# A change to a kernel

A Trainium2 kernel in raw Bass. Each change is traced through the code before it is run; then its result is given, and at the end why.

## The inputs

From the reference program:

~~~python
D_MODEL = 1024
BATCH = 1
SEQ = 512
DEPTH = 2
GRID_W = 64
CTX_LEN = 256
EPS = 1e-6
LRU_WIDTH = D_MODEL // 2
LRU_BLOCKS = 8
LRU_BLOCK_W = LRU_WIDTH // LRU_BLOCKS
LRU_C = 8.0
CONV_W = 4
CONV_LEFT = 2
ATT_HEADS = 4
ATT_DH = 64
ATT_DV = 2 * ATT_DH
ATT_QK_W = ATT_HEADS * 2 * ATT_DH
ATT_WIDTH = ATT_HEADS * ATT_DV
Q_BLOCK = 128
ROPE_BASE = 10000.0
EVEN_IN = 2 * LRU_WIDTH + 2 * ATT_QK_W + ATT_WIDTH
EVEN_MIX = LRU_WIDTH + ATT_WIDTH
S5_GROUP = 16
S5_GROUPS = D_MODEL // S5_GROUP
S5_STATE = 64
S5_CHUNK = 128
N_EXPERTS = 64
TOP_K = 6
D_EXPERT = 256
ROUTED_SCALE = 2.5
MOE_BLOCK = 128
kernel_name = 'hybrid_rglru_diffattn_s5_moe_prefix_dit'
~~~

The reference program's inputs, by name, type and shape:

~~~text
x: float32 [1, 512, 1024]
c: float32 [1, 1024]
ctx: float32 [1, 256, 1024]
c_ctx: float32 [1024]
mod_w: float32 [2, 1024, 6144]
mod_b: float32 [2, 6144]
norm1_g: float32 [2, 1024]
norm2_g: float32 [2, 1024]
ar_w_in: float32 [1, 1024, 2560]
ar_w_out: float32 [1, 1024, 1024]
lru_conv_w: float32 [1, 4, 512]
lru_conv_b: float32 [1, 512]
lru_lam: float32 [1, 2, 512]
lru_r_w: float32 [1, 2, 8, 64, 64]
lru_r_b: float32 [1, 2, 512]
lru_i_w: float32 [1, 2, 8, 64, 64]
lru_i_b: float32 [1, 2, 512]
attn_q_g: float32 [1, 64]
attn_k_g: float32 [1, 64]
attn_lam_q1: float32 [1, 64]
attn_lam_k1: float32 [1, 64]
attn_lam_q2: float32 [1, 64]
attn_lam_k2: float32 [1, 64]
attn_subln_g: float32 [1, 128]
s5_a_re: float32 [1, 2, 64, 64]
s5_a_im: float32 [1, 2, 64, 64]
s5_log_step: float32 [1, 2, 64, 64]
s5_b_re: float32 [1, 2, 64, 64, 16]
s5_b_im: float32 [1, 2, 64, 64, 16]
s5_c_re: float32 [1, 2, 64, 16, 64]
s5_c_im: float32 [1, 2, 64, 16, 64]
s5_d: float32 [1, 1024]
s5_glu_w: float32 [1, 1024, 2048]
s5_glu_b: float32 [1, 2048]
router_w: float32 [2, 1024, 64]
router_bias: float32 [2, 64]
exp_w_gate: float32 [2, 64, 1024, 256]
exp_w_up: float32 [2, 64, 1024, 256]
exp_w_down: float32 [2, 64, 256, 1024]
sh_w_gate: float32 [2, 1024, 256]
sh_w_up: float32 [2, 1024, 256]
sh_w_down: float32 [2, 256, 1024]
~~~

## The kernel

This version passes the check below. Parts that the changes do not touch are left out, as marked.

~~~python
import math
from contextlib import ExitStack
import numpy as np
import concourse.bass as bass
from concourse import mybir
F32, BF16, I32, U32 = mybir.dt.float32, mybir.dt.bfloat16, mybir.dt.int32, mybir.dt.uint32
ALU = mybir.AluOpType
ACT = mybir.ActivationFunctionType
AX = mybir.AxisListType
P = 128
D = 1024
KD = D // P
FE = 256
EPS = 1e-6
# ... lines 15 to 23 left out
        self.eng, self.sem, self.n = eng, sem, 0
# ... lines 25 to 27 left out
    def wait(self):
        self.eng.wait_ge(self.sem, self.n)
# ... lines 30 to 38 left out
LAT, CTX = 512, 256
NTOK = LAT + CTX
NL, NT0 = LAT // P, NTOK // P
LRU, LF = 512, 4
DH, DV, NH = 64, 128, 4
# ... lines 44 to 50 stand in the diff
            return ctx.enter_context(nc.sbuf_tensor(f"{name}_a", shape, dt))
        def sem(name):
            return nc.alloc_semaphore(f"{name}_a")
        hT = sb("hT", [P, KD, NTOK])
# ... lines 55 to 61 stand in the diff
        xa = sb("xa", [P, 2, XPAD])
        xc = sb("xc", [P, LF, XPAD])
        gate = sb("gate", [P, LF, NTOK])
        hs = sb("hs", [P, LF, NTOK])
        RIAT = sb("RIAT", [P, 4, 2, NTOK])
        R, I, A, T = (RIAT[:, j] for j in range(4))
# ... lines 68 to 79 stand in the diff
        sp1 = sb("sp1", [P, LF, 2])
# ... lines 81 to 93 left out
        oss = sb("oss", [P, NT0, NH])
# ... lines 95 to 105 stand in the diff
                 "lam_sum lam_exp chain achain")
        S = {n: sem(n) for n in names.split()}
# ... lines 108 to 120 left out
            return sum(len(key_groups(v)) for v in range(u + 1))
# ... lines 122 to 133 stand in the diff
            sp.dma_start(pv[7:9, :], io['lru_r_b'][0]).then_inc(rows_in, 16)
            sp.dma_start(pv[9:11, :], io['lru_i_b'][0]).then_inc(rows_in, 16)
            w = io['ar_w_in'][0].rearrange("(p k) n -> p k n", k=KD)
            for c, col in enumerate(CHUNKS):
# ... lines 138 to 140 left out
                if c == 0:
                    sp.wait_ge(bd_zero, 1)
                    for ri, name in enumerate(('lru_r_w', 'lru_i_w')):
                        for half in range(2):
                            for d in range(2):
                                src = io[name][0, d].rearrange("(f two) a e -> two a f e", two=2)[half]
# ... lines 147 to 157 left out
            sp.wait_ge(S['tm_mm'], 3 * NT0)
            sp.dma_start(w_out, io['ar_w_out'][0].rearrange("(k p) n -> p k n", p=P)).then_inc(wout_in, 16)
# ... lines 160 to 183 stand in the diff
                for s, a, b in ((0, 0, LAT), (1, LAT, NTOK)):
                    act.activation(hT[:, k, a:b], pair[:, a:b], ACT.Identity, bias=modc[:, s, 0, k:k + 1],
# ... lines 186 to 190 left out
            for f in range(LF):
                act.wait_ge(S['xa_mm'], f + 1)
# ... lines 193 to 206 stand in the diff
                for j in range(2):
                    for ri, dst in enumerate((R, I)):
# ... lines 209 to 213 left out
                        act.activation(dst[:, j, :], bank(lru_bank(n), NTOK), ACT.Sigmoid,
                                       bias=pcol[:, f, 7 + 2 * ri + d:8 + 2 * ri + d]).then_inc(S['sig_done'], 1)
# ... lines 216 to 274 left out
            for t in range(NT0):
                act.wait_ge(S['oT_mm'], t + 1)
                act.activation(ybT[:, :, t * P:(t + 1) * P], bank(4 + t % 3).rearrange("p (h n) -> p h n", n=P),
                               ACT.Copy).then_inc(S['oT_done'], 1)
# ... lines 279 to 295 stand in the diff
                for s, a, b in ((0, 0, LAT), (1, LAT, NTOK)):
                    dve.tensor_scalar(hT[:, k, a:b], pair[:, a:b], modc[:, s, 1, k:k + 1], modc[:, s, 0, k:k + 1],
                                      ALU.mult, ALU.add).then_inc(S['hT_dve'], 1)
            dve.wait_ge(S['pcol_mm'], 1)
            dve.tensor_copy(pcol[:], bank(4, LF * 11).rearrange("p (f v) -> p f v", v=11)).then_inc(S['pcol_done'], 1)
# ... lines 301 to 470 left out
                done(dve.tensor_tensor(x[:, t, :], x[:, t, :], tmp, ALU.add))
# ... lines 472 to 481 stand in the diff
                    last = pe.transpose(bank(2 * (k % 2), P, t * P), QK[:, t, :].rearrange("p (c k) -> p k c", k=KD)[:, k, :],
                                        ident[:])
# ... lines 484 to 645 left out
    ctx = ExitStack()
    with nc.cleanup_on_exit(), ctx:
        def sb(name, shape, dt=F32):
            return ctx.enter_context(nc.sbuf_tensor(f"{name}_l{layer}", shape, dt))
# ... lines 650 to 653 left out
        ident = sb("ident", [P, P])
# ... lines 655 to 664 left out
    ctx = ExitStack()
    with nc.cleanup_on_exit(), ctx:
        def sb(name, shape, dt=F32):
            return ctx.enter_context(nc.sbuf_tensor(f"{name}_r{layer}", shape, dt))
        def ps(name, shape):
            return ctx.enter_context(nc.psum_tensor(f"{name}_r{layer}", shape, F32))
        def sem(name):
            return nc.alloc_semaphore(f"{name}_r{layer}")
# ... lines 673 to 678 left out
        ss = sb("ss", [P, NT])
# ... lines 680 to 702 left out
        prior = sb("prior", [P, NE])
# ... lines 704 to 721 left out
        sq_done = sem("sq_done")
        var_done = sem("var_done")
# ... lines 724 to 745 left out
        chain = sem("chain")
# ... lines 747 to 1003 left out
def moe_loop(nc, io, st, layer, n_tok, rank, pick_rhs, iota_slot, table, ident, row_base):
    NT = n_tok // P
    NE = io['exp_w_gate'].shape[1]
    H = P // 2
# ... lines 1008 to 1014 left out
    ctx = ExitStack()
    with nc.cleanup_on_exit(), ctx:
        def sb(name, shape, dt=F32):
            return ctx.enter_context(nc.sbuf_tensor(f"{name}_m{layer}", shape, dt))
        def ps(name, shape):
            return ctx.enter_context(nc.psum_tensor(f"{name}_m{layer}", shape, F32))
        def sem(name):
            return nc.alloc_semaphore(f"{name}_m{layer}")
# ... lines 1023 to 1047 left out
        S = [{n: sem(f"{n}_{s}") for n in
              ("onehot_done gate_sum id_sum idx_mm idx_done pool_go xT_mm xT_done gu_mm silu_done hid_done hidT_mm hidT_done y_mm y_done").split()}
             for s in "wn"]
# ... lines 1051 to 1341 left out
def moe_combine(nc, io, st, layer, n_tok, ctx_tiles):
# ... lines 1343 to 1345 left out
    ctx = ExitStack()
    with nc.cleanup_on_exit(), ctx:
        def sem(name):
            return nc.alloc_semaphore(f"{name}_c{layer}")
        acc, acc1 = (ctx.enter_context(nc.sbuf_tensor(f"acc{k}_c{layer}", [P, NT, D], F32)) for k in range(2))
# ... lines 1351 to 1377 left out
SG, SI, SP_, SL = 64, 16, 64, 8
NQ = SL + 1
GB = 8
TWO_PI = 2.0 * math.pi
PI_PARTS = (6.28125, float(np.float32(TWO_PI - 6.28125)),
# ... lines 1383 to 1390 stand in the diff
            return ctx.enter_context(nc.sbuf_tensor(f"{name}_p", shape, dt))
# ... lines 1392 to 1402 stand in the diff
        par = sb("par", [P, 3, SG])
        v = sb("v", [P, 16, SG])
# ... lines 1405 to 1411 stand in the diff
        L8 = sb("L8", [P, 2, 2, SG])
# ... lines 1413 to 1418 stand in the diff
        KT = [sb(f"KT{b}", [P, 15 * SI]) for b in range(2)]
        acc = [ctx.enter_context(nc.psum_tensor(f"acc{b}_p", [P, 512], F32)) for b in range(3)]
        pR = ctx.enter_context(nc.psum_tensor("pR_p", [P, 1024], F32))
# ... lines 1422 to 1444 stand in the diff
            sp.dma_start(craw[:, 1, :], io['c_ctx'].rearrange("(p k) -> p k", k=KD)).then_inc(S['c_in'], 16)
# ... lines 1446 to 1480 stand in the diff
            act.activation(minus[:], ident[:], ACT.Copy, scale=-1.0).then_inc(S['minus_done'], 1)
# ... lines 1482 to 1485 left out
            for kind, n in ORDER:
# ... lines 1487 to 1494 left out
                if kind == 'chunk':
                    act.wait_ge(S['mm'], n + 1)
                    if n >= 3:
                        act.wait_ge(row_out[n % 3], 64 * (n // 3))
# ... lines 1499 to 1508 stand in the diff
                act.dma_start(io['s5_w'][:, n], Wt[n % 2][:].rearrange("p a g k i -> p (a g k i)")).then_inc(w_out[n % 2], 16)
                for half in range(2):
# ... lines 1511 to 1519 left out
                    for g in range(4):
                        act.activation(KT[half][32 * g:32 * g + SI, :], pK[32 * g:32 * g + SI, 0:15 * SI], ACT.Copy).then_inc(S['kt_done'], 1)
                    act.wait_ge(S['rt_done'], at + 1)
# ... lines 1523 to 1541 stand in the diff
                act.wait_ge(kt_out[b], 16 * NB)
        @block.vector
        def _(dve):
            done = Counter(dve, S['chain'])
# ... lines 1546 to 1551 stand in the diff
            re, im, step = par[:, 0], par[:, 1], v[:, 0]
# ... lines 1553 to 1609 left out
            dve.wait_ge(S['b_in'], 64)
# ... lines 1611 to 1624 stand in the diff
                mine, other = slice(64 * d, 64 * d + 64), slice(64 - 64 * d, P - 64 * d)
                dve.tensor_copy(Bd[d][mine], Bb[mine]).then_inc(S['bd_done'], 1)
# ... lines 1627 to 1630 left out
            dve.sem_inc(S['pw_done'], 1)
# ... lines 1632 to 1635 left out
            dve.sem_inc(S['pw_done'], 1)
            dve.wait_ge(S['d_in'], 16)
            dve.wait_ge(S['id1'], 1)
            dve.tensor_tensor(Dd[:], Dd[:], ident[:, 0:SI].rearrange("p (o i) -> p o i", o=1).to_broadcast([P, SG, SI]),
                              ALU.mult).then_inc(S['dd_done'], 1)
# ... lines 1641 to 1650 stand in the diff
                    return Pw[:, part, :, g].rearrange("p k (g o) -> p g k o", o=1).to_broadcast([P, GB, NQ, SI])
# ... lines 1652 to 1658 left out
                dve.tensor_tensor(flat[0], flat[0], mflat[0], ALU.subtract).then_inc(S['w_done'], 1)
# ... lines 1660 to 1667 stand in the diff
            pe.wait_ge(S['a_in'], 48)
# ... lines 1669 to 1672 left out
            for kind, n in ORDER:
                if (kind, n) == ('chunk', 2):
                    pe.wait_ge(S['cc_in'], 64)
                    pe.wait_ge(S['par_done'], 1)
                    for part, dst in enumerate((pR, pK)):
                        for t in range(8):
# ... lines 1679 to 1692 stand in the diff
                    at = 2 * n + half
# ... lines 1694 to 1713 left out
                    for d, k0, c0 in ((1, 1, 0), (0, 0, 7 * SI)):
                        for part in range(2):
                            for g in range(4):
                                last = pe.matmul(pK[32 * g:32 * g + SI, c0:c0 + SL * SI], Bd[d][:, part, n * GB + 4 * half + g, :],
                                                 Wt[h][:, part, 4 * half + g, k0:k0 + SL, :].rearrange("p k i -> p (k i)"),
                                                 start=(d == 1 and part == 0), stop=(d == 0 and part == 1),
                                                 skip_group_check=True)
# ... lines 1721 to 1724 left out
                    last.then_inc(S['kt_mm'], 1)
# ... lines 1726 to 1732 stand in the diff
        def sb(name, shape, dt=F32):
            return ctx.enter_context(nc.sbuf_tensor(f"{name}_s", shape, dt))
        def sem(name):
            return nc.alloc_semaphore(f"{name}_s")
        XS = sb("XS", [P, SL * D])
# ... lines 1738 to 1741 left out
        U = UV[:, 0:NCK * SG].rearrange("p (g c) -> p g c", c=NCK)
        VH = UV[:, NCK * SG:].rearrange("p (n a g) -> p n a g", a=2, g=SG)
        vrep = UV[0:SG, NCK * SG:NCK * SG + 5 * SL * SI].rearrange("p (v s j) -> p v s j", v=5, s=SL)
        glu = UV[:, 0:KD * 2 * D].rearrange("p (k n) -> p k n", k=KD)
        ZU = sb("ZU", [P, 2, SG * NCL])
        Xn = ZU[0:NCK].rearrange("p a n -> p (a n)").rearrange("p (g t j) -> p g t j", t=SL, j=SI)
        Z = ZU[:, 0].rearrange("p (b n) -> p b n", n=512)
        zT = ZU[:, 1].rearrange("p (k n) -> p k n", k=KD)
        Rb = [sb(f"Rb{b}", [P, 4, 2, P]) for b in range(3)]
# ... lines 1751 to 1756 left out
        ss = sb("ss", [NCK, SL])
# ... lines 1758 to 1776 stand in the diff
                sp.dma_start(X[:, 2 * j:2 * j + 2, :], xin.rearrange("(c t) d -> c t d", t=SL)[:, 2 * j:2 * j + 2, :])\
                  .then_inc(x_in[j], 16)
            for s in range(2):
                sp.dma_start(vec[:, 2 * s:2 * s + 2], io['modrow'][1, s, 0:2 * D].rearrange("(a g j) -> g a j", a=2, j=SI)).then_inc(S['vec_in'], 16)
# ... lines 1781 to 1791 stand in the diff
                                 xin[0:LAT].rearrange("(c t) d -> t c d", t=SL)[2 * m + hh]).then_inc(S['xres_in'], 16)
# ... lines 1793 to 1798 left out
            for b in range(2, NB):
                sp.wait_ge(S['o_mm'], b - 1)
                sp.dma_start(Wb[b % 2][:].rearrange("p a g k i -> p (a g k i)"), io['s5_w'][:, b]).then_inc(w_in[b % 2], 16)
                if b == 5:
                    sp.wait_ge(S['t_mm'], NB)
# ... lines 1804 to 1809 stand in the diff
        def _(pool):
            pool.memset(ident[:], 0.0).then_inc(S['id0'], 1)
            pool.wait_ge(S['id0'], 1)
            pool.affine_select(out=ident[:], in_=ident[:], compare_op=ALU.not_equal, fill=1.0, base=0,
# ... lines 1814 to 1819 stand in the diff
                for s in range(SL):
# ... lines 1821 to 1824 left out
        def _(act):
            for s in range(SL):
# ... lines 1827 to 1830 left out
                act.activation(UV[0:NCK, 0:D], X[:, s, :], ACT.Square,
                               accum_out=ss[:, s:s + 1]).then_inc(S['sq_done'], 1)
            act.wait_ge(S['var_done'], 1)
            act.activation(ss[:], ss[:], ACT.Sqrt).then_inc(S['sd_done'], 1)
            for hb in range(NHB):
                act.wait_ge(S['v_mm'], hb + 1)
                src = ps[0:64, (hb % 4) * 1024:(hb % 4 + 1) * 1024].rearrange("p (g e) -> p g e", g=4)[:, :, 0:2 * NCK]\
# ... lines 1838 to 1845 left out
            def gelu(b):
                act.wait_ge(S['o_mm'], b + 1)
                act.activation(Z[:, b, :].rearrange("p (t q i) -> p q t i", t=SL, q=4),
                               ps[:, b * 512:(b + 1) * 512].rearrange("p (q t i) -> p q t i", q=4, t=SL), ACT.Gelu_apprx_tanh).then_inc(S['z_done'], 1)
# ... lines 1850 to 1855 stand in the diff
            for b in range(NB):
# ... lines 1857 to 1861 left out
            turned(NB - 1)
# ... lines 1863 to 1868 stand in the diff
# ... lines 1869 to 1951 left out
# ... lines 1952 to 1957 stand in the diff
# ... lines 1958 to 1966 left out
                dve.tensor_tensor(b, gat, gb[:, D + n * 512:D + (n + 1) * 512], ALU.add).then_inc(S['sg_pre'], 1)
                done(dve.tensor_tensor(a, val, gb[:, c], ALU.add))
                done.wait()
                dve.sem_inc(S['out_used'], 1)
# ... lines 1971 to 1978 left out
        def _(pe):
# ... lines 1980 to 2008 left out
# ... lines 2009 to 2021 stand in the diff
# ... lines 2022 to 2030 left out
            def turn(b):
                pe.wait_ge(S['z_done'], b + 1)
                rows = Z[:, b, :].rearrange("p (t e) -> p t e", t=SL)
# ... lines 2034 to 2059 left out
def program(nc, io, out):
    def dram(name, shape, dt=F32):
# ... lines 2062 to 2069 stand in the diff
        io['s5_l8'] = dram('s5_l8', (P, 4 * SG))
# ... lines 2071 to 2074 left out
        def x_mid(t):
            return [(slice(0, P), io['x_mid'][t * P:(t + 1) * P, :])]
# ... lines 2077 to 2087 stand in the diff
    import concourse.bacc as bacc
# ... lines 2089 to 2091 left out
    arrays, io = {}, {}
    for name, a in inputs.items():
        arrays[f"in_{name}"] = np.ascontiguousarray(a)
        io[name] = nc.dram_tensor(f"in_{name}", a.shape, F32, kind="ExternalInput").ap()
# ... lines 2096 to 2099 left out
~~~

## The check

Each version is built for the chip and then run in the instruction-level simulator with its race detector on. The run must end, and the outputs must be finite and agree with the reference within bounds. A version can fail by a data race, a semaphore race, a deadlock, NaN or inf, wrong values, a read of memory that it has not written, or a refusal by the build. The simulator fills memory that was never written with NaN and refuses most reads of bytes that still belong to an earlier tile.

## Change 1, to the kernel above

~~~diff
--- before.py
+++ after.py
@@ -44,7 +44,7 @@
 XLAT, XCTX = 0, LAT + 3
 XPAD = LAT + CTX + 6
 def mixer0(nc, io, st):
-    x = st['x']
+    x, QK, ident, modc = st['x'], st['rows'], st['ident'], st['modc']
     ctx = ExitStack()
     with nc.cleanup_on_exit(), ctx:
         def sb(name, shape, dt=F32):
@@ -55,7 +55,6 @@
         qT, kT = hT[:, 0:NH, :], hT[:, NH:2 * NH, :]
         W = sb("W", [P, 2, KD, 512])
         w_out = W[:].rearrange("p a k (two n) -> p (a k two n)", two=1).rearrange("p (k n) -> p k n", n=D)
-        QK = sb("QK", [P, NT0, D])
         o = QK[:, 0:3, :].rearrange("p t d -> p (t d)").rearrange("p (t h d) -> p t h d", h=NH, d=DV)
         ybT = QK[:, 3:6, :].rearrange("p t d -> p (t d)").rearrange("p (h n) -> p h n", n=NTOK)
         V = sb("V", [P, NT0, NH * DV])
@@ -68,12 +67,7 @@
         flatR = RIAT[:].rearrange("p a b n -> p (a b) n")
         prob = [[flatR[:, 2 * b + m, :] for m in range(2)] for b in range(2)]
         probT = [flatR[:, 4 + b, :] for b in range(2)]
-        sqt = RIAT[:, 3].rearrange("p b n -> p (b n)")
-        ident = sb("ident", [P, P])
         g1 = xc[:].rearrange("p f n -> p (f n)")[:, 0:2 * D].rearrange("p (s d) -> p s d", s=2)
-        modc = sb("modc", [P, 2, 2, KD])
-        gcol = sb("gcol", [P, KD])
-        ss = sb("ss", [P, NT0])
         pv = sb("pv", [11, LRU])
         pcol = sb("pcol", [P, LF, 11])
         decay = sb("decay", [P, LF, 2])
@@ -95,11 +89,10 @@
         ps = ctx.enter_context(nc.psum_tensor("ps_a", [P, 8 * 512], F32))
         def bank(b, n=512, at=0):
             return ps[:, b * 512 + at:b * 512 + at + n]
-        x_in = [sem(f"x_in{t}") for t in range(NT0)]
-        small_in, tables_in, rows_in, bd_zero, bd_in, g1_in, wout_in = (sem(n) for n in
-                                                             ("small_in", "tables_in", "rows_in", "bd_zero", "bd_in", "g1_in", "wout_in"))
+        tables_in, rows_in, bd_zero, bd_in, g1_in, wout_in = (sem(n) for n in
+                                                             ("tables_in", "rows_in", "bd_zero", "bd_in", "g1_in", "wout_in"))
         w_in = [sem(f"w_in{b}") for b in range(2)]
-        names = ("ident_done sq_done var_done sd_done hn_done hT_mm hT_act hT_dve pcol_mm pcol_done pads_done xa_mm "
+        names = ("hT_mm hT_act hT_dve pcol_mm pcol_done pads_done xa_mm "
                  "xa_done conv_done gate_mm gate_done lru_mm sig_done at_done b2_done sqrt_done tm_mm tm_done lru_done "
                  "tail_mm qss_done qsd_done rope_done qkT_mm qkT_act qkT_dve s_mm max_done exp_done p_done pT_mm pT_done "
                  "o_mm o_done oss_done osd_done on_done oT_mm oT_done y_mm y_used decay_e decay_l decay_done "
@@ -122,12 +115,6 @@
         attended = bank(7, DV)
         @block.sync
         def _(sp):
-            for t in range(NT0):
-                src = io['x'][0, t * P:(t + 1) * P, :] if t < NL else io['ctx'][0, (t - NL) * P:(t - NL + 1) * P, :]
-                sp.dma_start(x[:, t, :], src).then_inc(x_in[t], 16)
-            for s in range(2):
-                sp.dma_start(modc[:, s], io['modrow'][0, s, 0:2 * D].rearrange("(j p k) -> p j k", j=2, k=KD)).then_inc(small_in, 16)
-            sp.dma_start(gcol[:], io['norm1_g'][0].rearrange("(p k) -> p k", k=KD)).then_inc(small_in, 16)
             sp.dma_start(pv[0:4, :], io['lru_conv_w'][0]).then_inc(rows_in, 16)
             sp.dma_start(pv[4:5, :], io['lru_conv_b']).then_inc(rows_in, 16)
             sp.dma_start(pv[5:7, :], io['lru_lam'][0]).then_inc(rows_in, 16)
@@ -160,24 +147,12 @@
         @block.gpsimd
         def _(pool):
             pool.memset(bd[:], 0.0).then_inc(bd_zero, 1)
-            pool.memset(ident[:], 0.0).then_inc(S['pads_done'], 1)
             for b in range(2):
                 for at, n in ((0, 2), (LAT + 2, 3), (XPAD - 1, 1)):
                     pool.memset(xa[:, b, at:at + n], 0.0).then_inc(S['pads_done'], 1)
-            pool.wait_ge(S['pads_done'], 7)
-            pool.affine_select(out=ident[:], in_=ident[:], compare_op=ALU.not_equal, fill=1.0, base=0,
-                               pattern=[[-1, P]], channel_multiplier=1).then_inc(S['ident_done'], 1)
         @block.scalar
         def _(act):
             done = Counter(act, S['achain'])
-            for t in range(NT0):
-                act.wait_ge(x_in[t], 16)
-                if t:
-                    act.wait_ge(S['sq_done'], t)
-                act.activation(hs[:, 0:2, :].rearrange("p a n -> p (a n)")[:, 0:D], x[:, t, :], ACT.Square,
-                               accum_out=ss[:, t:t + 1]).then_inc(S['sq_done'], 1)
-            act.wait_ge(S['var_done'], 1)
-            act.activation(ss[:], ss[:], ACT.Sqrt).then_inc(S['sd_done'], 1)
             for k in range(1, KD, 2):
                 act.wait_ge(S['hT_mm'], k + 1)
                 pair = bank(2 * (k % 2), NTOK)
@@ -193,14 +168,12 @@
                 if f >= 2:
                     act.wait_ge(S['conv_done'], f - 1)
                 else:
-                    act.wait_ge(S['pads_done'], 7)
+                    act.wait_ge(S['pads_done'], 6)
                 pair = bank(4 + 2 * (f % 2), NTOK)
                 act.activation(xa[:, f % 2, 2:2 + LAT], pair[:, 0:LAT], ACT.Copy).then_inc(S['xa_done'], 1)
                 act.activation(xa[:, f % 2, LAT + 5:LAT + 5 + CTX], pair[:, LAT:NTOK], ACT.Copy).then_inc(S['xa_done'], 1)
             def gelu(f):
                 act.wait_ge(S['gate_mm'], f + 1)
-                if f == 0:
-                    act.wait_ge(S['hn_done'], NT0)
                 act.activation(gate[:, f, :], bank(4 + 2 * (f % 2), NTOK), ACT.Gelu_apprx_tanh).then_inc(S['gate_done'], 1)
             def lru(r):
                 d, fp = ROUNDS[r]
@@ -279,17 +252,6 @@
         @block.vector
         def _(dve):
             done = Counter(dve, S['chain'])
-            dve.wait_ge(small_in, 16 * 3)
-            for s in range(2):
-                done(dve.scalar_tensor_tensor(out=modc[:, s, 1, :], in0=modc[:, s, 1, :], scalar=1.0, in1=gcol[:],
-                                              op0=ALU.add, op1=ALU.mult))
-            dve.wait_ge(S['sq_done'], NT0)
-            done(dve.tensor_scalar(ss[:], ss[:], 1.0 / D, EPS, ALU.mult, ALU.add))
-            done.wait()
-            dve.reciprocal(ss[:], ss[:]).then_inc(S['var_done'], 1)
-            dve.wait_ge(S['sd_done'], 1)
-            for t in range(NT0):
-                dve.tensor_scalar(QK[:, t, :], x[:, t, :], ss[:, t:t + 1], None, ALU.mult).then_inc(S['hn_done'], 1)
             for k in range(0, KD, 2):
                 dve.wait_ge(S['hT_mm'], k + 1)
                 pair = bank(2 * (k % 2), NTOK)
@@ -472,10 +434,7 @@
             done.wait()
         @block.tensor
         def _(pe):
-            pe.wait_ge(S['ident_done'], 1)
             for k in range(KD):
-                if k == 0:
-                    pe.wait_ge(S['hn_done'], NT0)
                 if k >= 2:
                     pe.wait_ge(S['hT_act' if k % 2 else 'hT_dve'], 2 * (k // 2))
                 for t in range(NT0):
@@ -1383,8 +1342,22 @@
             float(TWO_PI - 6.28125 - float(np.float32(TWO_PI - 6.28125))))
 PI_SAFE = 3.1415925
 ROUND = 1.5 * 2 ** 23
-def prepare(nc, io):
-    NC = 6 * D // 512
+MOD_N = 6 * D // 512
+MOD_EARLY = [(0, n) for n in range(MOD_N)] + [(1, n) for n in range(4)]
+MOD_LATE = [(1, n) for n in range(4, MOD_N)]
+def mod_weights(io, layer, n):
+    return io['mod_w'].rearrange("l (p k) n -> l p k n", k=KD)[layer, :, :, n * 512:(n + 1) * 512]
+def mod_product(pe, acc, layer, n, pick, bias, cT, w):
+    for j in range(4):
+        pe.matmul(acc[32 * j:32 * j + 2, 0:P], pick[:, layer * MOD_N + n, :], bias[:, j * P:(j + 1) * P], start=True, stop=False,
+                  skip_group_check=True)
+    for k in range(KD):
+        for j in range(4):
+            last = pe.matmul(acc[32 * j:32 * j + 2, 0:P], cT[:, k, :], w[:, k, j * P:(j + 1) * P], start=False, stop=(k == KD - 1),
+                             skip_group_check=True)
+    return last
+def prepare(nc, io, st):
+    x, rows, ident, modc, cT = (st[name] for name in ('x', 'rows', 'ident', 'modc', 'cT'))
     ctx = ExitStack()
     with nc.cleanup_on_exit(), ctx:
         def sb(name, shape, dt=F32):
@@ -1392,11 +1365,12 @@
         def sem(name):
             return nc.alloc_semaphore(f"{name}_p")
         craw = sb("craw", [P, 2, KD])
-        cT = sb("cT", [P, KD, 2])
-        w = [sb(f"w{b}", [P, KD, 512]) for b in range(3)]
+        w = [sb(f"w{b}", [P, KD, 512]) for b in range(2)]
         row = [sb(f"row{b}", [P, 128]) for b in range(3)]
-        fold = sb("fold", [P, 2, 4 * 6 * D // P])
-        ident = sb("ident", [P, P])
+        bias = sb("bias", [P, 512])
+        pick = sb("pick", [P, 2 * MOD_N, 2])
+        gcol = sb("gcol", [P, KD])
+        ss = sb("ss", [P, NT0])
         minus = sb("minus", [P, P])
         araw = sb("araw", [SG, 3, 2, SP_])
         ccraw = sb("ccraw", [P, 2, 8, 2, SP_])
@@ -1405,7 +1379,6 @@
         C = sb("C", [P, 2, SG, SI])
         B = sb("B", [P, 2, SG, SI])
         Bb = sb("Bb", [P, 2, SG, SI])
-        tB = sb("tB", [P, SG, SI])
         Bd = [B, ccraw[:].rearrange("p a t d n -> p (a t d n)").rearrange("p (a g j) -> p a g j", a=2, g=SG)]
         N = sb("N", [P, 2, NQ, SG])
         Pw = sb("Pw", [P, 2, NQ, SG])
@@ -1413,6 +1386,7 @@
         Dd = sb("Dd", [P, SG, SI])
         Wt = [sb(f"Wt{b}", [P, 2, GB, NQ, SI]) for b in range(2)]
         Wm = sb("Wm", [P, 2, GB, NQ, SI])
+        tB = Wm[:].rearrange("p a g k i -> p (a g k i)")[:, 0:SG * SI].rearrange("p (g i) -> p g i", i=SI)
         Rt = [sb(f"Rt{b}", [P, 2, GB, SL, SI]) for b in range(2)]
         Rm = [sb(f"Rm{b}", [P, 2, GB, SL, SI]) for b in range(2)]
         RT = [sb(f"RT{b}", [P, 4, 2, P]) for b in range(2)]
@@ -1422,23 +1396,19 @@
         pK = ctx.enter_context(nc.psum_tensor("pK_p", [P, 1024], F32))
         names = ("d_in dd_done c_in c_done a_in cc_in b_in id0 id1 mm par_mm par_done c_mm c_copied step_done ang_done "
                  "sin_done exp_done bb_done bd_done pw_done l8_out w_done rm_done minus_done kt_zero rt_mm rt_done kt_mm kt_done "
-                 "fold_in folded mod_out row_done chain")
+                 "row_done bias_zero bias_in pick_done x_in sq_done var_done sd_done rows_done small_in modc_done chain")
         S = {n: sem(n) for n in names.split()}
-        w_in = [sem(f"w_in{b}") for b in range(3)]
+        w_in = [sem(f"w_in{b}") for b in range(2)]
         row_out = [sem(f"row_out{b}") for b in range(3)]
         w_out = [sem(f"w_out{b}") for b in range(2)]
         rt_out = [sem(f"rt_out{b}") for b in range(2)]
         kt_out = [sem(f"kt_out{b}") for b in range(2)]
         block = ctx.enter_context(nc.Block())
-        wm = io['mod_w'].rearrange("l (p k) n -> l p k n", k=KD)
-        NCH, NB = 2 * NC, SG // GB
-        HEAD = 12
+        NCH, NB = len(MOD_EARLY), SG // GB
+        HEAD = NCH - NB
         ORDER = [('chunk', n) for n in range(HEAD)]
         for b in range(NB):
-            ORDER += [('batch', b)] + [('chunk', HEAD + (3 * b + 1) // 2 + j) for j in range(2 - b % 2)]
-        assert len(ORDER) == NCH + NB
-        def fold_view(dram):
-            return dram.rearrange("l s n -> (l s n)").rearrange("(p c) -> p c", p=P)
+            ORDER += [('batch', b), ('chunk', HEAD + b)]
         @block.sync
         def _(sp):
             sp.dma_start(craw[:, 0, :], io['c'].rearrange("o (p k) -> (o p) k", k=KD)).then_inc(S['c_in'], 16)
@@ -1446,35 +1416,37 @@
             for j, n in enumerate(('s5_a_re', 's5_a_im', 's5_log_step')):
                 sp.dma_start(araw[:, j], io[n][0].rearrange("d g p -> g d p")).then_inc(S['a_in'], 16)
             sp.dma_start(Dd[:].rearrange("p g i -> p (g i)"), io['s5_d'].to_broadcast([P, SG * SI])).then_inc(S['d_in'], 16)
-            for n in range(NCH):
-                if n >= 3:
-                    sp.wait_ge(S['mm'], n - 2)
-                c = (n % NC) * 512
-                sp.dma_start(w[n % 3][:], wm[n // NC, :, :, c:c + 512]).then_inc(w_in[n % 3], 16)
+            sp.dma_start(gcol[:], io['norm1_g'][0].rearrange("(p k) -> p k", k=KD)).then_inc(S['small_in'], 16)
+            for n, (layer, c) in enumerate(MOD_EARLY):
+                if n >= 2:
+                    sp.wait_ge(S['mm'], n - 1)
+                sp.dma_start(w[n % 2][:], mod_weights(io, layer, c)).then_inc(w_in[n % 2], 16)
+                if n == 0:
+                    sp.wait_ge(S['bias_zero'], 1)
+                    sp.dma_start(bias[0:2 * MOD_N, :], io['mod_b'].rearrange("l (n c) -> (l n) c", c=512)).then_inc(S['bias_in'], 16)
+                if n == HEAD - 1:
+                    for t in range(NT0):
+                        src = io['x'][0, t * P:(t + 1) * P, :] if t < NL else io['ctx'][0, (t - NL) * P:(t - NL + 1) * P, :]
+                        sp.dma_start(x[:, t, :], src).then_inc(S['x_in'], 16)
+                if n == HEAD:
+                    for m in range(4):
+                        sp.wait_ge(row_out[m % 3], 64 * (m // 3 + 1))
+                    for s in range(2):
+                        sp.dma_start(modc[:, s], io['modrow'][0, s, 0:2 * D].rearrange("(j p k) -> p j k", j=2, k=KD))\
+                          .then_inc(S['small_in'], 16)
         @block.gpsimd
         def _(pool):
             pool.memset(ident[:], 0.0).then_inc(S['id0'], 1)
+            pool.wait_ge(S['id0'], 1)
+            pool.affine_select(out=ident[:], in_=ident[:], compare_op=ALU.not_equal, fill=1.0, base=0,
+                               pattern=[[-1, P]], channel_multiplier=1).then_inc(S['id1'], 1)
+            pool.memset(bias[:], 0.0).then_inc(S['bias_zero'], 1)
             for part, n in enumerate(('s5_c_re', 's5_c_im')):
                 for d in range(2):
                     pool.dma_start(ccraw[:, part, :, d, :], io[n][0, d].rearrange("(t a) i p -> (a i) t p", a=8)).then_inc(S['cc_in'], 16)
             for part, n in enumerate(('s5_b_re', 's5_b_im')):
                 for d in range(2):
                     pool.dma_start(B[d * 64:d * 64 + 64, part], io[n][0, d].rearrange("g p j -> p g j")).then_inc(S['b_in'], 16)
-            pool.wait_ge(S['id0'], 1)
-            pool.affine_select(out=ident[:], in_=ident[:], compare_op=ALU.not_equal, fill=1.0, base=0,
-                               pattern=[[-1, P]], channel_multiplier=1).then_inc(S['id1'], 1)
-            pool.wait_ge(S['bb_done'], 1)
-            pool.wait_ge(S['pw_done'], 1)
-            for b in range(NB):
-                if b >= 2:
-                    pool.wait_ge(S['rt_mm'], 2 * (b - 1))
-                g = slice(b * GB, (b + 1) * GB)
-                for part in range(2):
-                    for m, dst in enumerate((Rt, Rm)):
-                        slots = Pw[:, m if part == 0 else 1 - m, SL:0:-1, g]
-                        pool.tensor_tensor(dst[b % 2][:, part], slots.rearrange("p k (g o) -> p g k o", o=1).to_broadcast([P, GB, SL, SI]),
-                                           Bb[:, m, g, :].rearrange("p g (o j) -> p g o j", o=1).to_broadcast([P, GB, SL, SI]),
-                                           ALU.mult).then_inc(S['rm_done'], 1)
         @block.scalar
         def _(act):
             act.wait_ge(S['id1'], 1)
@@ -1499,10 +1471,17 @@
                     for j in range(4):
                         act.activation(row[n % 3][32 * j:32 * j + 2, :], acc[n % 3][32 * j:32 * j + 2, 0:P], ACT.Copy).then_inc(S['row_done'], 1)
                     act.wait_ge(S['row_done'], 4 * (n + 1))
-                    c = (n % NC) * 512
+                    layer, c = MOD_EARLY[n]
                     for j in range(4):
-                        act.dma_start(io['modraw'][n // NC, :, c + j * P:c + (j + 1) * P], row[n % 3][32 * j:32 * j + 2, :])\
+                        act.dma_start(io['modrow'][layer, :, c * 512 + j * P:c * 512 + (j + 1) * P], row[n % 3][32 * j:32 * j + 2, :])\
                            .then_inc(row_out[n % 3], 16)
+                    if n == HEAD:
+                        for t in range(NT0):
+                            act.wait_ge(S['x_in'], 16 * NT0)
+                            act.activation(rows[:, t, :], x[:, t, :], ACT.Square, accum_out=ss[:, t:t + 1]).then_inc(S['sq_done'], 1)
+                    if n == HEAD + 4:
+                        act.wait_ge(S['var_done'], 1)
+                        act.activation(ss[:], ss[:], ACT.Sqrt).then_inc(S['sd_done'], 1)
                     continue
                 g0 = n * GB
                 act.wait_ge(S['w_done'], 2 * (n + 1))
@@ -1523,19 +1502,11 @@
                     act.dma_start(io['s5_r'][:, at], RT[half][:].rearrange("p g t c -> p (g t c)")).then_inc(rt_out[half], 16)
                     act.wait_ge(S['kt_done'], 4 * (at + 1))
                     act.dma_start(io['s5_kt'][g0 + 4 * half:g0 + 4 * half + 4].rearrange("g j c -> (g j) c"), KT[half][:])                       .then_inc(kt_out[half], 16)
-            for b in range(3):
-                act.wait_ge(row_out[b], 64 * (NCH // 3))
-            act.dma_start(fold[:, 0], fold_view(io['modraw'])).then_inc(S['fold_in'], 16)
-            for layer in range(2):
-                for s in range(2):
-                    act.dma_start(fold[(2 * layer + s) * 32:(2 * layer + s) * 32 + 32, 1],
-                                  io['mod_b'][layer].rearrange("(p c) -> p c", p=32)).then_inc(S['fold_in'], 16)
-            act.wait_ge(S['folded'], 1)
-            act.dma_start(fold_view(io['modrow']), fold[:, 0]).then_inc(S['mod_out'], 16)
             act.wait_ge(S['pw_done'], 2)
             act.dma_start(io['s5_l8'], L8[:].rearrange("p a b g -> p (a b g)")).then_inc(S['l8_out'], 16)
-            act.wait_ge(S['mod_out'], 16)
             act.wait_ge(S['l8_out'], 16)
+            for m in range(3):
+                act.wait_ge(row_out[m], 64 * len(range(m, NCH, 3)))
             for b in range(2):
                 act.wait_ge(w_out[b], 16 * (NB // 2))
                 act.wait_ge(rt_out[b], 16 * NB)
@@ -1546,6 +1517,9 @@
             t4 = v[:, 4]
             for b in range(2):
                 dve.memset(KT[b][:], 0.0).then_inc(S['kt_zero'], 1)
+            dve.wait_ge(S['id1'], 1)
+            dve.tensor_copy(pick[:], ident[:, 0:2 * MOD_N].rearrange("p (n o) -> p n o", o=1).to_broadcast([P, 2 * MOD_N, 2]))\
+               .then_inc(S['pick_done'], 1)
             dve.wait_ge(S['par_mm'], 1)
             dve.tensor_copy(par[:], pR[:, 0:3 * SG].rearrange("p (j g) -> p j g", j=3)).then_inc(S['par_done'], 1)
             dve.wait_ge(S['par_done'], 1)
@@ -1611,14 +1585,14 @@
             qre, qim = (v[:, j].rearrange("p (g o) -> p g o", o=1).to_broadcast([P, SG, SI]) for j in (8, 9))
             done.wait()
             done(dve.tensor_tensor(Bb[:, 0], B[:, 0], qre, ALU.mult))
-            done(dve.tensor_tensor(tB[:], B[:, 1], qim, ALU.mult))
+            done(dve.tensor_tensor(tB, B[:, 1], qim, ALU.mult))
             done(dve.tensor_tensor(Bb[:, 1], B[:, 1], qre, ALU.mult))
             done.wait()
-            done(dve.tensor_tensor(Bb[:, 0], Bb[:, 0], tB[:], ALU.subtract))
-            done.wait()
-            done(dve.tensor_tensor(tB[:], B[:, 0], qim, ALU.mult))
-            done.wait()
-            dve.tensor_tensor(Bb[:, 1], Bb[:, 1], tB[:], ALU.add).then_inc(S['bb_done'], 1)
+            done(dve.tensor_tensor(Bb[:, 0], Bb[:, 0], tB, ALU.subtract))
+            done.wait()
+            done(dve.tensor_tensor(tB, B[:, 0], qim, ALU.mult))
+            done.wait()
+            dve.tensor_tensor(Bb[:, 1], Bb[:, 1], tB, ALU.add).then_inc(S['bb_done'], 1)
             dve.wait_ge(S['bb_done'], 1)
             dve.wait_ge(S['c_mm'], 2)
             for d in range(2):
@@ -1641,10 +1615,31 @@
             dve.wait_ge(S['c_copied'], 2)
             for b in range(NB):
                 h = b % 2
+                if b == 4:
+                    dve.wait_ge(S['sq_done'], NT0)
+                    done(dve.tensor_scalar(ss[:], ss[:], 1.0 / D, EPS, ALU.mult, ALU.add))
+                    done.wait()
+                    dve.reciprocal(ss[:], ss[:]).then_inc(S['var_done'], 1)
+                    dve.wait_ge(S['small_in'], 48)
+                    for s in range(2):
+                        dve.scalar_tensor_tensor(out=modc[:, s, 1, :], in0=modc[:, s, 1, :], scalar=1.0, in1=gcol[:],
+                                                 op0=ALU.add, op1=ALU.mult).then_inc(S['modc_done'], 1)
+                if b == 6:
+                    dve.wait_ge(S['sd_done'], 1)
+                    for t in range(NT0):
+                        dve.tensor_scalar(rows[:, t, :], x[:, t, :], ss[:, t:t + 1], None, ALU.mult).then_inc(S['rows_done'], 1)
+                g = slice(b * GB, (b + 1) * GB)
+                if b >= 2:
+                    dve.wait_ge(S['rt_mm'], 2 * (b - 1))
+                for part in range(2):
+                    for m, dst in enumerate((Rt, Rm)):
+                        slots = Pw[:, m if part == 0 else 1 - m, SL:0:-1, g]
+                        dve.tensor_tensor(dst[h][:, part], slots.rearrange("p k (g o) -> p g k o", o=1).to_broadcast([P, GB, SL, SI]),
+                                          Bb[:, m, g, :].rearrange("p g (o j) -> p g o j", o=1).to_broadcast([P, GB, SL, SI]),
+                                          ALU.mult).then_inc(S['rm_done'], 1)
                 if b >= 2:
                     dve.wait_ge(w_out[h], 16 * (b // 2))
                     dve.wait_ge(S['kt_mm'], 2 * (b - 1))
-                g = slice(b * GB, (b + 1) * GB)
                 def cb(part):
                     return C[:, part, g, :].rearrange("p g (o i) -> p g o i", o=1).to_broadcast([P, GB, NQ, SI])
                 def pb(part):
@@ -1660,8 +1655,6 @@
                 dve.scalar_tensor_tensor(out=flat[1], in0=flat[1], scalar=-1.0, in1=mflat[1], op0=ALU.mult,
                                          op1=ALU.subtract).then_inc(S['w_done'], 1)
                 dve.wait_ge(S['w_done'], 2 * (b + 1))
-            dve.wait_ge(S['fold_in'], 16 * 5)
-            dve.tensor_tensor(fold[:, 0], fold[:, 0], fold[:, 1], ALU.add).then_inc(S['folded'], 1)
         @block.tensor
         def _(pe):
             pe.wait_ge(S['id1'], 1)
@@ -1679,14 +1672,13 @@
                             last = pe.transpose(dst[:, t * P:(t + 1) * P], ccraw[:, part, t].rearrange("a d p -> a (d p)"), ident[:])
                         last.then_inc(S['c_mm'], 1)
                 if kind == 'chunk':
-                    pe.wait_ge(w_in[n % 3], 16 * (n // 3 + 1))
+                    if n == 0:
+                        pe.wait_ge(S['pick_done'], 1)
+                        pe.wait_ge(S['bias_in'], 16)
+                    pe.wait_ge(w_in[n % 2], 16 * (n // 2 + 1))
                     if n >= 3:
                         pe.wait_ge(S['row_done'], 4 * (n - 2))
-                    for k in range(KD):
-                        for j in range(4):
-                            last = pe.matmul(acc[n % 3][32 * j:32 * j + 2, 0:P], cT[:, k, :], w[n % 3][:, k, j * P:(j + 1) * P],
-                                             start=(k == 0), stop=(k == KD - 1))
-                    last.then_inc(S['mm'], 1)
+                    mod_product(pe, acc[n % 3], *MOD_EARLY[n], pick, bias, cT, w[n % 2]).then_inc(S['mm'], 1)
                     continue
                 h = n % 2
                 for half in range(2):
@@ -1726,7 +1718,7 @@
 def s5_mixer(nc, io, st):
     NCL, NCC = 64, 32
     NCK = NCL + NCC
-    x = st['x']
+    x, cT = st['x'], st['cT']
     xin = io['x_mid']
     ctx = ExitStack()
     with nc.cleanup_on_exit(), ctx:
@@ -1758,19 +1750,27 @@
         ident = sb("ident", [P, P])
         gb = x[:, NL:NL + 2, :].rearrange("p t d -> p (t d)")
         g1 = UV[:, KD * 2 * D:KD * 2 * D + D]
+        w = [ZU[:, b].rearrange("p (k n) -> p k n", k=KD) for b in range(2)]
+        bias = XS[:, 4096:4096 + 512]
+        pick = XS[:, 4608:4608 + 4 * MOD_N].rearrange("p (n s) -> p n s", s=2)
+        row = [Rb[2][:].rearrange("p g t c -> p (g t c)")[:, b * P:(b + 1) * P] for b in range(3)]
         sv, sg = ([Rb[j][:].rearrange("p g t c -> p (g t c)")[:, b * 512:(b + 1) * 512] for b in range(2)] for j in range(2))
         ps = ctx.enter_context(nc.psum_tensor("ps_s", [P, 8 * 512], F32))
         names = ("xres_in vec_in l8_in gb_in id0 id1 sq_done var_done sd_done xn_done rep_done vec_mm vec_done "
                  "uT_mm u_mul u_done v_mm va_done vd_done powers rec t_mm sf_done sb_done o_mm z_done "
-                 "zT_mm zt_act zt_dve glu_mm sg_pre sg_done out_used chain glu_in0 glu_in1")
+                 "zT_mm zt_act zt_dve glu_mm sg_pre sg_done out_used chain bias_zero bias_in pick_done mod_mm row_done glu_in0 glu_in1")
         S = {n: sem(n) for n in names.split()}
         x_in = [sem(f"x_in{j}") for j in range(4)]
         r_in = [sem(f"r_in{b}") for b in range(3)]
         w_in = [sem(f"w_in{b}") for b in range(2)]
         t_in = [sem(f"t_in{b}") for b in range(2)]
+        m_in = [sem(f"m_in{b}") for b in range(2)]
+        row_out = [sem(f"row_out{b}") for b in range(3)]
         block = ctx.enter_context(nc.Block())
         NHB, NB = SG // 4, SG // GB
         CTX_OPS, STEPS = 4 * 5, NCL - 1
+        def mod_acc(n):
+            return ps[:, (5 + n % 3) * 512:(6 + n % 3) * 512]
         @block.sync
         def _(sp):
             for j in range(4):
@@ -1781,11 +1781,19 @@
             sp.dma_start(vec[:, 4], io['norm1_g'][1].rearrange("(g j) -> g j", j=SI)).then_inc(S['vec_in'], 16)
             sp.dma_start(lam[:, 0].rearrange("p a b g -> p (a b g)"), io['s5_l8']).then_inc(S['l8_in'], 16)
             for hb in range(NHB):
+                if hb == 3:
+                    sp.wait_ge(S['bias_zero'], 1)
+                    sp.dma_start(bias[0:2 * MOD_N], io['mod_b'].rearrange("l (n c) -> (l n) c", c=512)).then_inc(S['bias_in'], 16)
                 if hb >= 3:
                     sp.wait_ge(S['v_mm'], hb - 2)
                 sp.dma_start(Rb[hb % 3][:].rearrange("p g t c -> p (g t c)"), io['s5_r'][:, hb]).then_inc(r_in[hb % 3], 16)
             for b in range(2):
                 sp.dma_start(Wb[b][:].rearrange("p a g k i -> p (a g k i)"), io['s5_w'][:, b]).then_inc(w_in[b], 16)
+            sp.wait_ge(S['uT_mm'], 4)
+            for n, (layer, c) in enumerate(MOD_LATE):
+                if n >= 2:
+                    sp.wait_ge(S['mod_mm'], n - 1)
+                sp.dma_start(w[n % 2], mod_weights(io, layer, c)).then_inc(m_in[n % 2], 16)
             for m in range(NL):
                 for hh in range(2):
                     sp.dma_start(x[hh * 64:hh * 64 + 64, m, :],
@@ -1804,6 +1812,8 @@
                     sp.wait_ge(S['sf_done'], NB)
                     sp.wait_ge(S['sb_done'], NB)
                     glu_half(0)
+            for b in range(2):
+                sp.wait_ge(row_out[b], 64)
             sp.dma_start(g1, io['modrow'][1, 0:1, 2 * D:3 * D].to_broadcast([P, D])).then_inc(S['gb_in'], 16)
             glu_half(1)
         @block.gpsimd
@@ -1814,6 +1824,11 @@
                                pattern=[[-1, P]], channel_multiplier=1).then_inc(S['id1'], 1)
             for j in range(4):
                 pool.wait_ge(x_in[j], 16)
+            pool.wait_ge(S['xn_done'], SL)
+            pool.memset(bias, 0.0).then_inc(S['bias_zero'], 1)
+            pool.wait_ge(S['id1'], 1)
+            pool.tensor_copy(pick, ident[:, 0:2 * MOD_N].rearrange("p (n o) -> p n o", o=1).to_broadcast([P, 2 * MOD_N, 2]))\
+                .then_inc(S['pick_done'], 1)
             for b in range(NB):
                 if b >= 2:
                     pool.wait_ge(S['t_mm'], b - 1)
@@ -1850,6 +1865,16 @@
             def turned(b):
                 act.wait_ge(S['zT_mm'], b + 1)
                 act.activation(zT[:, b, :], ps[:, b * 512:(b + 1) * 512], ACT.Copy).then_inc(S['zt_act'], 1)
+            for n, (layer, c) in enumerate(MOD_LATE):
+                act.wait_ge(S['mod_mm'], n + 1)
+                if n >= 3:
+                    act.wait_ge(row_out[n % 3], 64 * (n // 3))
+                for j in range(4):
+                    act.activation(row[n % 3][32 * j:32 * j + 2, :], mod_acc(n)[32 * j:32 * j + 2, 0:P], ACT.Copy).then_inc(S['row_done'], 1)
+                act.wait_ge(S['row_done'], 4 * (n + 1))
+                for j in range(4):
+                    act.dma_start(io['modrow'][layer, :, c * 512 + j * P:c * 512 + (j + 1) * P], row[n % 3][32 * j:32 * j + 2, :])\
+                       .then_inc(row_out[n % 3], 16)
             act.wait_ge(S['rec'], CTX_OPS + 4 * STEPS + 1)
             for b in range(3):
                 states(b)
@@ -1863,6 +1888,8 @@
             for u in range(8):
                 act.wait_ge(S['sg_pre'], u + 1)
                 act.activation(sg[u % 2], sg[u % 2], ACT.Sigmoid).then_inc(S['sg_done'], 1)
+            for m in range(3):
+                act.wait_ge(row_out[m], 64 * len(range(m, len(MOD_LATE), 3)))
         @block.vector
         def _(dve):
             done = Counter(dve, S['chain'])
@@ -1952,6 +1979,7 @@
             def turned(b):
                 dve.wait_ge(S['zT_mm'], b + 1)
                 dve.tensor_copy(zT[:, b, :], ps[:, b * 512:(b + 1) * 512]).then_inc(S['zt_dve'], 1)
+            dve.wait_ge(S['mod_mm'], len(MOD_LATE))
             for b in range(NB):
                 states(b)
             for b in range(0, NB, 2):
@@ -2009,13 +2037,27 @@
             pe.wait_ge(S['vd_done'], 2 * NHB)
             def out_of(b, h, q):
                 return ps[64 * h:64 * h + 64, b * 512 + q * P:b * 512 + (q + 1) * P]
+            def modulation(n):
+                if n == 0:
+                    pe.wait_ge(S['pick_done'], 1)
+                    pe.wait_ge(S['bias_in'], 16)
+                pe.wait_ge(m_in[n % 2], 16 * (n // 2 + 1))
+                if n >= 3:
+                    pe.wait_ge(S['row_done'], 4 * (n - 2))
+                mod_product(pe, mod_acc(n), *MOD_LATE[n], pick, bias, cT, w[n % 2]).then_inc(S['mod_mm'], 1)
             for b in range(NB):
+                if b == 5:
+                    for n in range(5, len(MOD_LATE)):
+                        modulation(n)
+                    pe.wait_ge(S['row_done'], 4 * len(MOD_LATE))
                 pe.wait_ge(t_in[b % 2], 16 * SL * (b // 2 + 1))
                 for q in range(4):
                     for h in range(2):
                         last = pe.matmul(out_of(b, h, q), U[:, b * GB + 4 * h + q, 0:NCL], Tb[b % 2][:, 4 * h + q, :],
                                          start=(q == 0), stop=False, skip_group_check=True)
                 last.then_inc(S['t_mm'], 1)
+                if b < 5:
+                    modulation(b)
             def from_states(b):
                 pe.wait_ge(w_in[b % 2], 16 * (b // 2 + 1))
                 pe.wait_ge(S['sf_done'], b + 1)
@@ -2062,8 +2104,8 @@
         return nc.dram_tensor(name, shape, dt).ap()
     with ExitStack() as ctx:
         x = ctx.enter_context(nc.sbuf_tensor("x", [P, NT0, D], F32))
-        for name in ('modraw', 'modrow'):
-            io[name] = dram(name, (2, 2, 6 * D))
+        cT = ctx.enter_context(nc.sbuf_tensor("cT", [P, KD, 2], F32))
+        io['modrow'] = dram('modrow', (2, 2, 6 * D))
         io['s5_r'] = dram('s5_r', (P, SG // 4, 4 * 2 * P))
         io['s5_w'] = dram('s5_w', (P, SG // GB, 2 * GB * NQ * SI))
         io['s5_kt'] = dram('s5_kt', (SG, 32, 15 * SI))
@@ -2077,11 +2119,14 @@
         def x_final(t):
             steps = out[0].rearrange("(c s) d -> s c d", s=SL)
             return [(slice(64 * j, 64 * j + 64), steps[2 * t + j]) for j in range(2)]
-        prepare(nc, io)
-        mixer0(nc, io, {'x': x})
+        with ExitStack() as early:
+            head = {name: early.enter_context(nc.sbuf_tensor(name, shape, F32)) for name, shape in
+                    (('rows', [P, NT0, D]), ('ident', [P, P]), ('modc', [P, 2, 2, KD]))}
+            prepare(nc, io, {'x': x, 'cT': cT, **head})
+            mixer0(nc, io, {'x': x, **head})
         moe_blocks(nc, io, {'x': x, 'moe_h': moe_h, 'moe_acc': moe_acc, 'item_table': table, 'x_out': x_mid},
                    0, NTOK, NT0 - NL)
-        s5_mixer(nc, io, {'x': x})
+        s5_mixer(nc, io, {'x': x, 'cT': cT})
         moe_blocks(nc, io, {'x': x, 'moe_h': moe_h[0:LAT], 'moe_acc': [a[0:LAT] for a in moe_acc], 'item_table': table,
                             'x_out': x_final}, 1, LAT, 0)
 def kernel(**inputs):
~~~

### Trace

1. The diff in order.
 - `mixer0`: takes `QK`, `ident`, `modc` from `st`. Loads, squares, norm and their waits go; pad memsets count 6.
 - `prepare`: `MOD_EARLY`/`MOD_LATE` and `mod_product` are new. `w` has 2 buffers, `fold` goes, `tB` lies in `Wm`, and `bias`, `pick`, `gcol`, `ss` are new.
 - `prepare` scheduling: x, `modc` and norm work sit between batches, and `Rt`/`Rm` products move from GpSimd to VectorE.
 - `s5_mixer`: eight late chunks use `ZU` halves, `XS` columns from 4096, `Rb[2]` and banks 5 to 7.
 - `program`: shared `cT`, scoped `rows`, `ident`, `modc`; `modraw` goes.

2. Does `prepare` fit? Bytes per partition:
 - Outer: x 24576, cT 64, rows 24576, ident 512, modc 128 = 49856.
 - craw 64, w 32768, row 1536, bias 2048, pick 192, gcol 32, ss 24, minus 512, araw 1536, ccraw 8192, par 768, v 4096 bring 101624.
 - C, B, Bb 24576; N, Pw 9216; L8 1024; Dd 4096: 140536.
 - Wt 18432, Wm 9216, Rt and Rm 32768, RT 8192, KT 1920: 211064.
 The Trainium skill (SBUF) gives about 208 KiB. About 1.7 KiB stays free even with small padding. Later phases gain 64 bytes for `cT`; `mixer0` also drops `gcol` and `ss`.

3. Chunk counts. `MOD_EARLY` has 12 + 4 = 16, so `HEAD` = 8 and `ORDER` covers 0..7, then batch b with chunk 8+b. Load n waits for `mm` >= n-1: n=2 needs 1, n=9 needs 8, n=15 needs 14, each the previous use of that `w` buffer. Accumulator reuse at n=3 needs `row_done` 4, at n=15 needs 52. Final DMA waits are 6, 5 and 5 times 64. These agree.

4. Does the bias product give the right sum? `mod_b` becomes 24 rows of 512. `bias` is zeroed in full before its DMA, closed by `sp.wait_ge(S['bias_zero'], 1)`. `pick[:, layer * MOD_N + n, :]` is an identity column doubled, so it selects row 12*layer+n for both outputs. Its source follows `id1`. Each j starts its own group at partitions 32j. The Trainium skill (PSUM) makes the zero region bank by written quadrant, so four `start=True` groups in one bank do not clear each other, and each has the bias before its eight `start=False` products.

5. Can `modc` be read from DRAM early? Columns 0:2048 are chunks 0 to 3. SP waits `row_out[0]`, `[1]`, `[2]` at 64 and `[0]` at 128. Chunk 3 is issued on that semaphore only after ACT saw 64; chunk 6 only after 128. No other chunk's increment can satisfy these waits. `small_in` is 16 for gcol plus 32 for modc, and VectorE waits 48.

6. Norm in `prepare`. Six x loads share `x_in`, and the wait is for the full 96. Squares go to distinct `rows[:, t, :]`, so there is no overlap among them. VectorE waits `sq_done` 6, updates `ss`, does `done.wait()`, then takes the reciprocal; ACT waits `var_done`; VectorE waits `sd_done` before overwriting `rows`. Is there a circular wait? ACT reaches chunk 12 after batch 4; VectorE issues `var_done` before batch 4 and needs `sd_done` only at b=6. PE chunk 12 needs nothing from b=6. No cycle results.

7. Moved `Rt`/`Rm` products. Four increments per batch, as before. At b=2 the wait is `rt_mm` 2, at b=7 it is 12, which covers batch b-2. `Bb` is covered by `bb_done`, and the old GpSimd readers took `Pw` after `pw_done`; VectorE now reads it behind the same point. The lines just before the `sem_inc` are left out. `tB` takes 1024 of `Wm`'s 2304 elements; its last reader increments `bb_done`, which VectorE waits for before any batch writes `Wm`.

8. `mixer0` after the removal. Pads are 2 × 3 = 6, matching `pads_done`. `rows`, `ident` and `modc` are written in the prior block, whose exit separates the phases. Only `gelu` loses a wait beside its source, and it writes `gate`, not the removed square scratch `hs`. The `modc` DMAs were waited inside `prepare`.

9. `s5_mixer` weights in `ZU`. Each half holds 64*64 = 4096 elements, exactly 8*512. `Xn` lies there first, and SP waits `uT_mm` 4. The lines that increment `uT_mm` are left out, so whether 4 is its final count is not settled. The later `Z` and `zT` writes follow `o_mm`, which PE issues after all eight products; MATMULs complete in program order by the Trainium skill (TensorE).

10. `XS` columns 4096 to 4704. `X` is read there until normalisation; GpSimd waits `xn_done` 8 before writing bias and then `pick`, the latter after `id1`. The full 128 partitions are written by the memset and copy. Other views of `XS` are left out. Both later state writers are held: VectorE by `mod_mm` 8 and ACT by `row_done` 32.

11. Row buffers and banks. `row` lies in `Rb[2]`, last read by V product 14, before any modulation on PE. Products 0..7 use banks 5,6,7,5,6,7,5,6, while t products 0..4 use banks 0..4. Before b=5 come products 5..7, then `pe.wait_ge(S['row_done'], 4 * len(MOD_LATE))`, that is 32, so ACT has read every result before banks 5 to 7 restart. Is ACT reading bank 5 while PE writes product 3 there? PE waits `row_done` 4 first. The earlier V occupants end with `vd_done` 32; the ACT side's `va_done` wait is not printed.

12. Progress in `s5_mixer`. SP's bias wait at hb=3 depends on x and vec loads already issued. Late load n=2 needs `mod_mm` 1, which needs load 0, bias and `t_in[0]`. GpSimd issues the T loads after its copy. ACT runs the row loop before waiting for `rec`, so PE is not blocked on the recurrence. No cycle appears.

13. Late DRAM reads. Gate columns 2048:3072 are chunks 4 and 5, late items 0 and 1; SP waits 64 on `row_out[0]` and `[1]`, and item 3 waits for 64 before adding. The final waits 3, 3, 2 times 64 finish the rest before the second expert phase. `cT` is held at program level.

14. Weighing: no printed fault is certain. The riskiest accesses are the overlays in `ZU` and `XS`; `sp.wait_ge(S['uT_mm'], 4)` and `pool.wait_ge(S['xn_done'], SL)` guard their starts, with the unseen uT count and views as residual risk. The tight space sum closes with room. A pass is forecast.

Verdict before the run: it passes the check (chance of passing: 77 in 100).

### Result

The version passed the check.

## Why change 1 passed

A near version failed with a data race:

~~~text
RaceCondition: Single-core race (core 0)
WRITE(XS_s) without proper synchronization with prior op READ(XS_s) which is PE instruction #4898, but this WRITE is only synchronized with PE instructions through #4605.
Prior Instruction I-11531 :  PE Matmult wait:S[row_done_s]>=20 out=[dt.float32@ps_s_set+3072:[[4096, 2], [1, 128]]] in=[dt.float32@XS_s_set+4096:[[8192, 128], [1, 128]], dt.float32@XS_s_set+4654:[[8192, 128], [1, 2]]] start_tensor_calc=True stop_tensor_calc=False tile_size=(128, 32) tile_position=(0, 0) 
[cut]
~~~

From that version to this one:

~~~diff
--- before.py
+++ after.py
@@ -1980,4 +1980,5 @@
                 dve.wait_ge(S['zT_mm'], b + 1)
                 dve.tensor_copy(zT[:, b, :], ps[:, b * 512:(b + 1) * 512]).then_inc(S['zt_dve'], 1)
+            dve.wait_ge(S['mod_mm'], len(MOD_LATE))
             for b in range(NB):
                 states(b)
~~~

The easiest place to break was the overlay in `s5_mixer`: `bias = XS[:, 4096:4096 + 512]` and `pick` from column 4608 share `XS` with data that VectorE later rewrites. PE reads both in every late product, while the VectorE body runs on its own queue.

The near version lacked only `dve.wait_ge(S['mod_mm'], len(MOD_LATE))` before `states(b)`. Its message names the reader: a Matmult reading `XS_s` at +4096 and +4654. Offset 4654 is 4608 + 2·23, so `pick` entry 23, layer 1 chunk 11, late item 7. PSUM offset 3072 is bank 6 = 5 + 7 % 3, and its wait `row_done_s` >= 20 is 4·(7 − 2). The writer was ordered only through PE #4605, before reader #4898. The message does not name the writing engine; from the fix it is likely VectorE in `states`.

`mod_mm` rises once per product, on the last matmul, so 8 means all eight have finished reading. ACT's own `states` calls come after `act.wait_ge(S['row_done'], 4 * (n + 1))`, which ends at 32 and needs `mod_mm` 8. The deciding rule, that an overlaid write must be ordered after the last read, comes from the message; the Trainium skill's overview page likewise says that engines run in parallel and synchronise only through semaphores.

On a chip. No chip run of this version is shown, and a pass in the simulator leaves that open.

The trace in hindsight. The forecast was right. Step 10 decided it: it named the VectorE wait on `mod_mm` 8 and ACT's `row_done` 32 as what holds the state writers. Step 10 is false in "`XS` columns 4096 to 4704": `pick` holds 4·12 = 48 columns, so the range ends at 4656. Step 8 is false in "Only `gelu` loses a wait": PE also loses its waits on `ident_done` and `hn_done`. Steps 9, 10 and 11 left the `uT_mm` count, other `XS` views and ACT's `va_done` wait open; the pass settles them for the simulator. Step 12's "`GpSimd` issues the T loads after its copy" and step 7's `pw_done` point rest on left-out lines.

To carry over. When weights, bias or selector data are overlaid on a buffer that another engine rewrites later, check that each rewriting engine waits for the last matmul that reads them, not only that the first write of the overlay is guarded.
